# Forward pass of three hybrid token-mixing blocks over 1024 tokens

A Trainium2 kernel in Tile, and a series of changes to it. Each change is traced through the code, then its result is given.

The kernel runs three residual blocks in sequence on 1024 tokens of width 1024, each mixing tokens in several branches and adding projected results to the rows in `X`. Most weight products run on the tensor engine as three F32R passes (`mm3`) over high and low parts. Working rows come from one pool tag, `row`, with `ROW_BUFS = 34` slots, while weights rotate through the `big` pool and matmul outputs through two-deep PSUM tags `mm`, `tp` and `ax`. Branch results that must wait, such as `gated`, `mixd` and `yd`, pass through DRAM tiles, and `out_add` and `out_last` multiply mixed rows by host-packed 512-row parts of the output weights. Waits between engines and DMAs are generated from the traced reads and writes in code order, and a slot is reused once its tile's last accessor has finished.

## The inputs

The reference program's inputs, by name, type and shape:

~~~text
x: float32 [1, 1024, 1024]
norm_mix_g: float32 [1, 1024]
w_in: float32 [1, 1024, 2592]
w_a2_fwd: float32 [1, 16, 256]
b_a_fwd: float32 [1, 256]
w_a2_bwd: float32 [1, 16, 256]
b_a_bwd: float32 [1, 256]
gla_norm_g: float32 [1, 4, 128]
sgu_norm_g: float32 [1, 4, 128]
w_s: float32 [1, 4, 128, 128]
b_s: float32 [1, 4, 128]
w_out: float32 [1, 1024, 1024]
norm_mlp_g: float32 [1, 1024]
w_mlp1: float32 [1, 1024, 4096]
w_mlp2: float32 [1, 4096, 1024]
final_norm_g: float32 [1024]
ln_emb_g_2: float32 [1024]
ln_emb_b_2: float32 [1024]
w_in_2: float32 [1, 1024, 6688]
conv_w_2: float32 [1, 5, 1536]
conv_b_2: float32 [1, 1536]
A_log_fwd_2: float32 [1, 16]
A_log_bwd_2: float32 [1, 16]
dt_bias_fwd_2: float32 [1, 16]
dt_bias_bwd_2: float32 [1, 16]
D_skip_2: float32 [1, 16]
ssm_norm_g_2: float32 [1, 1024]
lambda_q1_2: float32 [1, 64]
lambda_k1_2: float32 [1, 64]
lambda_q2_2: float32 [1, 64]
lambda_k2_2: float32 [1, 64]
subln_g_2: float32 [1, 128]
w_out_2: float32 [1, 2048, 1024]
ln_g_2: float32 [1, 1024]
ln_b_2: float32 [1, 1024]
p_3: float32 [1, 1, 1024, 256]
ln_g_3: float32 [1, 1024]
w_in_3: float32 [1, 1024, 7168]
conv_w_3: float32 [1, 31, 1024]
conv_b_3: float32 [1, 1024]
cnorm_g_3: float32 [1, 1024]
cnorm_b_3: float32 [1, 1024]
w_pw2_3: float32 [1, 1024, 1024]
b_pw2_3: float32 [1, 1024]
lb_logits_3: float32 [2, 1024]
onorm_g_3: float32 [1, 1024]
w_out_3: float32 [1, 2048, 1024]
pe_norm_g_3: float32 [1, 1024]
w_pg_3: float32 [1, 1024, 1024]
w_pp_3: float32 [1, 256, 1024]
final_g_3: float32 [1024]
~~~

## The kernel

This version passes the check below. Parts that the changes do not touch are left out, as marked.

~~~python
import math
from contextlib import ExitStack
import numpy as np
import concourse.bass as bass
import concourse.tile as tile
from concourse import mybir
from concourse._compat import with_exitstack
from concourse.masks import make_identity
F32 = mybir.dt.float32
F32R = mybir.dt.float32r
BF16 = mybir.dt.bfloat16
U8 = mybir.dt.uint8
I32 = mybir.dt.int32
AF = mybir.ActivationFunctionType
OP = mybir.AluOpType
AX = mybir.AxisListType
PSUM = bass.MemoryType.PSUM
DRAM = bass.MemoryType.DRAM
S = 1024
NT = 8
ROW_BUFS = 34
LOW = 2000
A = 3
MAN = ('PE', 'DVE', 'Activation', 'Pool')
PCOLS = {}
# ... lines 26 to 34 left out
NPCOL = _n
class Kern:
    def __init__(self, ctx, tc, a):
# ... lines 38 to 41 left out
        self.cst = e(tc.tile_pool(name="cst", bufs=1))
        self.big = e(tc.tile_pool(name="big", bufs=2))
        self.rows = e(tc.tile_pool(name="rows", bufs=ROW_BUFS))
        self.sm = e(tc.tile_pool(name="sm", bufs=2))
        self.ps = e(tc.tile_pool(name="ps", bufs=2, space=PSUM))
        self.dr = e(tc.tile_pool(name="dr", bufs=1, space=DRAM))
        c = self.cst
        self.pv = c.tile([128, NPCOL], F32, name="pv")
        self.ident = c.tile([128, 128], F32, name="ident")
        make_identity(nc, self.ident)
    def consts(self):
        self.nc.sync.dma_start(self.pv, self.a["params"])
    def row(self, dt=F32, name="r", shape=(128, 1024)):
        return self.rows.tile(list(shape), dt, name=name, tag="row")
    def mm(self, shape=(128, 1024)):
        return self.ps.tile(list(shape), F32, name="mm", tag="mm")
    def tp(self, shape=(128, 4, 128)):
        return self.ps.tile(list(shape), F32, name="tp", tag="tp")
    def ax(self, shape=(128, 4, 128)):
        return self.ps.tile(list(shape), F32, name="ax", tag="ax")
    def small(self, shape, name, dt=F32, bufs=2):
        return self.sm.tile(list(shape), dt, name=name, tag=name, bufs=bufs)
    def p(self, name, i=0, n=1):
        o, w = PCOLS[name]
        return self.pv[:, o + i:o + i + n]
    def dram(self, name, shape, dt=F32):
        return self.dr.tile(list(shape), dt, name=name, tag=name)
# ... lines 69 to 74 left out
    def weights(self, src, shape):
        nc = self.nc
        low = nc.gpsimd if self.pool_low else nc.vector
        raw = self.big.tile([128, 2048], F32, name="wraw", tag="wraw")
        nc.sync.dma_start(raw, src)
        hi = self.big.tile([128, 2048], F32R, name="whi", tag="whi")
        lo = self.big.tile([128, 2048], F32R, name="wlo", tag="wlo")
        for s in (slice(0, 1024), slice(1024, 2048)):
            nc.scalar.copy(hi[:, s], raw[:, s])
            low.tensor_sub(lo[:, s], raw[:, s], hi[:, s].bitcast(F32))
        v = lambda t: t.rearrange("p (k c) -> p k c", k=shape[0])
        return v(hi), v(lo)
    def mm3(self, out, lhs, rhs, first=True, last=True):
        t = self.nc.tensor
        t.matmul(out, lhs[0], rhs[0], start=first, stop=False)
        t.matmul(out, lhs[0], rhs[1], start=False, stop=False)
        t.matmul(out, lhs[1], rhs[0], start=False, stop=last)
    def proj_t(self, w, j, hT, m=128):
        out = self.mm((m, 1024))
        nk = len(hT)
        for h in range(2):
            for k in range(nk):
                s = slice(h * 512, h * 512 + 512)
                c = slice(j * m, j * m + m)
                self.mm3(out[:, s], (w[0][:, k, c], w[1][:, k, c]), (hT[k][0][:, s], hT[k][1][:, s]),
                         k == 0, k == nk - 1)
        return out
    def proj_t2(self, w, hT, mid=None):
        out = [self.mm(), self.mm()]
        for h in range(2):
            if h and mid:
                mid()
            s = slice(h * 512, h * 512 + 512)
            for j in range(2):
                c = slice(j * 128, j * 128 + 128)
                for k in range(8):
                    self.mm3(out[j][:, s], (w[0][:, k, c], w[1][:, k, c]), (hT[k][0][:, s], hT[k][1][:, s]), k == 0, k == 7)
        return out
    def proj_n(self, w, hT, toks, n, out=None):
        if out is None:
            out = self.mm((128, len(toks), n))
        nk = len(hT)
        for i, t in enumerate(toks):
            s = slice(t * 128, t * 128 + 128)
            for k in range(nk):
                self.mm3(out[:, i], (hT[k][0][:, s], hT[k][1][:, s]), (w[0][:, k], w[1][:, k]),
                         k == 0, k == nk - 1)
        return out
    def split(self, src, name="h", pool=False):
        hi, lo = self.row(F32R, name + "h"), self.row(F32R, name + "l")
        self.nc.scalar.copy(hi, src)
        (self.nc.gpsimd if pool else self.nc.vector).tensor_sub(lo, src, hi.bitcast(F32))
        return hi, lo
    def rsqrt(self, ssq, shape, scale, eps, name="rs"):
        nc = self.nc
        if len(shape) > 2:
            r = self.row(name=name, shape=[128, 3] + shape[1:])
            v, y, t = r[:, 0], r[:, 1], r[:, 2]
        else:
            v, y, t = (self.small(shape, name + x) for x in "vyt")
        k, d = 0.703952253, 1.0 + 3.1e-7
        nc.vector.tensor_scalar(v, ssq, scale, eps, op0=OP.mult, op1=OP.add)
        nc.vector.tensor_scalar(y.bitcast(I32), v.bitcast(I32), 1, None, op0=OP.logical_shift_right)
        nc.vector.tensor_scalar(y.bitcast(I32), y.bitcast(I32), -1, 0x5F1FFFF9, op0=OP.mult, op1=OP.add)
        for c, e in ((-1.0, 2.38924456), (-0.5 * k ** 3 * d, 1.5 * k * d)):
            nc.vector.tensor_mul(t, y, y)
            nc.vector.scalar_tensor_tensor(t, t, c, v, op0=OP.mult, op1=OP.mult)
            nc.vector.scalar_tensor_tensor(y, t, e, y, op0=OP.add, op1=OP.mult)
        return y
    def rms_rows(self, X, t0, eps, out=None, n=2):
        rs = self.rms_stats(X, t0, eps, n)
        for i in range(n):
            self.nc.vector.tensor_scalar((out or X)[t0 + i], X[t0 + i], rs[:, i:i + 1], None, op0=OP.mult)
    def rms_stats(self, X, t0, eps, n=2):
        ssq = self.small([128, n], f"ssq{n}r", bufs=4)
        for i in range(n):
            self.nc.scalar.activation(self.sm.tile([128, 1024], BF16, name="junk", tag="cb"), X[t0 + i], AF.Square, accum_out=ssq[:, i:i + 1])
        return self.rsqrt(ssq, [128, n], 1.0 / 1024, eps, f"rs{n}r")
    def ln_stats(self, X, t0, eps, sums):
# ... lines 154 to 156 left out
        for i in range(2):
            self.nc.scalar.activation(self.sm.tile([128, 1024], BF16, name="junk", tag="cb"), X[t0 + i], AF.Square, bias=m[:, i:i + 1], accum_out=ssq[:, i:i + 1])
        return m, self.rsqrt(ssq, [128, 2], 1.0 / 1024, eps, "rs2r")
    def new_hT(self):
        return [(self.row(F32R, "hTh"), self.row(F32R, "hTl")) for _ in range(8)]
    def turn(self, hT, half, xn, g, b=None):
        nc = self.nc
        xn = xn[half * 4:half * 4 + 4]
        for k in range(8):
            p = self.tp()
            for i in range(4):
                nc.tensor.transpose(p[:, i], xn[i][:, k * 128:k * 128 + 128], self.ident)
            s = slice(half * 512, half * 512 + 512)
            hi, lo = hT[k][0][:, s], hT[k][1][:, s]
            pf = p.rearrange("p a b -> p (a b)")
            gc = self.p(g, k)
            if b is None:
                nc.scalar.activation(hi, pf, AF.Copy, scale=gc)
                nc.vector.scalar_tensor_tensor(lo, pf, gc, hi.bitcast(F32), op0=OP.mult, op1=OP.subtract)
            else:
                f = self.row(name="lnf", shape=(128, 512))
                nc.scalar.activation(f, pf, AF.Identity, bias=self.p(b, k), scale=gc)
                nc.scalar.copy(hi, f)
                nc.vector.tensor_sub(lo, f, hi.bitcast(F32))
    def load_rows(self, src, ts=range(8)):
        X = []
        for t in ts:
            r = self.row(name="X")
            self.nc.sync.dma_start(r, src[t * 128:t * 128 + 128])
            X.append(r)
        return X
    def out_add(self, X, mixT, wname, g0, banks=False):
        for c in range(2):
            w = self.weights(self.a[wname][g0, c], (4, 512))
            for t0 in range(0, 8, 2):
                if banks:
                    for t in (t0, t0 + 1):
                        p = (self.ax if t % 2 else self.tp)((128, 1, 512))
                        self.proj_n(w, mixT, (t,), 512, p)
                        x = X[t][:, c * 512:c * 512 + 512]
                        self.nc.vector.tensor_add(x, p[:, 0], x)
                    continue
                p = self.proj_n(w, mixT, (t0, t0 + 1), 512)
                for i in range(2):
                    x = X[t0 + i][:, c * 512:c * 512 + 512]
                    self.nc.vector.tensor_add(x, p[:, i], x)
    def out_last(self, X, mixT, wname, done, pre, sums=None):
        w = [self.weights(self.a[wname + "_l"][i], (2, 1024)) for i in range(2)]
        for ts, ks in ((range(4), range(4)), (range(4, 8), range(2)), (range(4, 8), range(2, 4))):
            for t in ts:
                p = self.mm()
                for c in range(2):
                    s = slice(c * 512, c * 512 + 512)
                    for k in ks:
                        m = mixT[k]
                        tc = slice(t * 128, t * 128 + 128)
                        self.mm3(p[:, s], (m[0][:, tc], m[1][:, tc]), (w[k // 2][0][:, k % 2, s], w[k // 2][1][:, k % 2, s]),
                                 k == ks[0], k == ks[-1])
                if ks[-1] == 3 and sums is not None:
                    self.nc.vector.scalar_tensor_tensor(X[t], p, 0.0, X[t], op0=OP.add, op1=OP.add, accum_out=sums[:, t:t + 1])
                else:
                    self.nc.vector.tensor_add(X[t], p, X[t])
                if ks[-1] == 3:
                    with self.tc.high_priority():
                        done(t)
            if ks[-1] == 1:
                self.first = pre()
    def mix_load(self, d, k0):
# ... lines 225 to 229 left out
        return out
    def mix_rows(self, d, k0):
        return [self.split(r, "mx") for r in self.mix_load(d, k0)]
    def gate2(self, p, out):
        t = self.row(name="gt")
        self.nc.scalar.activation(t, p, AF.Tanh, scale=0.5)
        self.nc.vector.scalar_tensor_tensor(out, t, 1.0, p, op0=OP.add, op1=OP.mult)
def block(f):
    def g(K, X):
        with K.tc.tile_pool(name=f.__name__, bufs=1) as K.blk:
            return f(K, X)
    return g
@block
def block1(K, X):
# ... lines 244 to 265 left out
    waf = K.blk.tile([128, 8, 32], F32, name="waf")
    nc.sync.dma_start(waf, a["w_a1"])
    wah, wal = (K.blk.tile([128, 8, 32], F32R, name=n) for n in ("wah", "wal"))
# ... lines 269 to 271 left out
    aT = K.blk.tile([32, 1024], F32, name="aT")
    nc.scalar.copy(aT, p)
    w2 = K.blk.tile([32, 4, 128], F32, name="w2a")
# ... lines 275 to 277 left out
    scm = K.blk.tile([128, 1024], BF16, name="scm")
# ... lines 279 to 284 left out
    mk = K.blk.tile([128, 2, 128], U8, name="mk1")
# ... lines 286 to 291 left out
    for dst, gi, sc in ((kd, 6, 1.0), (qd, 7, 0.125)):
        w = K.weights(a["w_in1"][gi], (8, 256))
        for j in range(2):
# ... lines 295 to 297 left out
            nc.sync.dma_start(dst[2 * j:2 * j + 2].rearrange("h d t -> (h d) t"), r)
    v3 = lambda t: t.rearrange("p (n c) -> p n c", c=64)
    def decays(h):
        e, m = K.row(name="le"), K.row(name="lm")
        for s in range(2):
            sl = slice(s * 512, s * 512 + 512)
            p = K.ax((128, 512))
            nc.tensor.matmul(p, w2[:, h], aT[:, sl], start=True, stop=True)
            nc.scalar.activation(e[:, sl], p, AF.Abs, bias=K.p("ba", h))
            nc.vector.tensor_scalar(m[:, sl], p, K.p("ba", h), 0.0, op0=OP.add, op1=OP.min)
        nc.scalar.activation(e, e, AF.Exp, scale=-1.0)
        nc.scalar.activation(e, e, AF.Ln, bias=1.0)
        nc.vector.tensor_sub(m, m, e)
        c = K.row(name="cum")
        nc.vector.tensor_tensor_scan(c[0:64], scm[0:64], m[0:64], 0.0, op0=OP.mult, op1=OP.add)
        nc.vector.tensor_tensor_scan(c[64:128, ::-1], scm[64:128, ::-1], m[64:128, ::-1], 0.0, op0=OP.mult, op1=OP.add)
        return c
    def gla_load(h):
        kk, qq, V = K.row(name="kk"), K.row(name="qq"), K.row(name="V", shape=(128, 8, 128))
        for u in range(2):
            nc.sync.dma_start(kk[64 * u:64 * u + 64], kd[h])
            nc.sync.dma_start(qq[64 * u:64 * u + 64], qd[h])
        nc.sync.dma_start(V, vd[h])
        return kk, qq, V
    def gla_prep(c, kk, qq):
        c3 = v3(c)
        cm, cl, dec = (K.small([128, 16], n) for n in ("cm", "cl", "dec"))
        nc.vector.tensor_copy(cm[0:64], c3[0:64, :, 32])
        nc.vector.tensor_copy(cm[64:128], c3[64:128, :, 31])
        nc.vector.tensor_copy(cl[0:64], c3[0:64, :, 63])
        nc.vector.tensor_copy(cl[64:128], c3[64:128, :, 0])
        nc.scalar.activation(dec, cl, AF.Exp, scale=1.0 / 16)
        qi, ki, kl = (K.row(name=n) for n in ("qi", "ki", "kl"))
        nc.vector.tensor_tensor(v3(kl), c3, cl[:, :, None].to_broadcast([128, 16, 64]), op=OP.subtract)
        nc.scalar.activation(kl, kl, AF.Exp, scale=-1.0 / 16)
        nc.vector.tensor_mul(kl, kl, kk)
        nc.vector.tensor_tensor(v3(qi), c3, cm[:, :, None].to_broadcast([128, 16, 64]), op=OP.subtract)
        nc.scalar.activation(ki, qi, AF.Exp, scale=-1.0 / 16)
        nc.vector.tensor_mul(ki, ki, kk)
        nc.scalar.activation(qi, qi, AF.Exp, scale=1.0 / 16)
        nc.vector.tensor_mul(qi, qi, qq)
        nc.scalar.activation(c, c, AF.Exp, scale=1.0 / 16)
        nc.gpsimd.tensor_mul(c, c, qq)
        return dec, qi, ki, kl
    def gla(h, qb, V, dec, qi, ki, kl):
        kn = K.row(name="kn", shape=(128, 8, 128))
        for half in range(2):
            p = K.tp()
            for i in range(4):
                t = half * 4 + i
                nc.tensor.transpose(p[:, i], kl[:, t * 128:t * 128 + 128], K.ident)
            nc.scalar.copy(kn[:, half * 4:half * 4 + 4], p)
        kv = [K.row(name="kv", shape=(128, 8, 128)) for _ in range(2)]
        for q in range(2):
            for u in range(2):
                p = K.ax()
                pr = slice(64 * u, 64 * u + 64)
                for i in range(4):
                    t = q * 4 + i
                    nc.tensor.matmul(p[:, i], kn[pr, t], V[pr, t], start=True, stop=True)
                nc.scalar.copy(kv[q][:, u::2], p)
        AT = K.row(name="AT", shape=(128, 8, 128))
        nc.gpsimd.memset(AT, 0.0)
        for half in range(2):
            for dr in range(2):
                p = K.ax()
                for i in range(4):
                    s = slice((half * 4 + i) * 128, (half * 4 + i) * 128 + 128)
                    pr = slice(64 * dr, 64 * dr + 64)
                    nc.tensor.matmul(p[:, i], ki[pr, s], qi[pr, s], start=True, stop=True)
                nc.vector.copy_predicated(AT[:, half * 4:half * 4 + 4], mk[:, dr:dr + 1].to_broadcast([128, 4, 128]), p)
        Si = [K.row(name="Si", shape=(128, 8, 128)) for _ in range(2)]
        at = lambda L, n: L[n // 8][:, n % 8]
        nc.gpsimd.memset(at(Si, 0)[0:64], 0.0)
        nc.gpsimd.memset(at(Si, 15)[64:128], 0.0)
        for n in range(15):
            f, b = slice(0, 64), slice(64, 128)
            m = 15 - n
            nc.vector.scalar_tensor_tensor(at(Si, n + 1)[f], at(Si, n)[f], dec[f, n:n + 1], at(kv, n)[f], op0=OP.mult, op1=OP.add)
            nc.vector.scalar_tensor_tensor(at(Si, m - 1)[b], at(Si, m)[b], dec[b, m:m + 1], at(kv, m)[b], op0=OP.mult, op1=OP.add)
        on = K.row(name="on", shape=(128, 8, 128))
        for half in range(2):
            p = K.ax()
            for i in range(4):
                t = half * 4 + i
                nc.tensor.matmul(p[:, i], AT[:, t], V[:, t], start=True, stop=False, skip_group_check=True)
                for u in range(2):
                    n = 2 * t + u
                    nc.tensor.matmul(p[64 * u:64 * u + 64, i], qb[:, n * 64:n * 64 + 64], at(Si, n), start=False, stop=True, skip_group_check=True)
            nc.scalar.copy(on[:, half * 4:half * 4 + 4], p)
        sq = K.row(name="osq", shape=(128, 8, 128))
        nc.gpsimd.tensor_mul(sq, on, on)
        ssq = K.small([128, 8], "ssq8")
        nc.vector.tensor_reduce(ssq, sq, axis=AX.X, op=OP.add)
        rs = K.rsqrt(ssq, [128, 8], 1.0 / 128, 1e-6, "rs8")
        nc.vector.tensor_tensor(on, on, rs[:, :, None].to_broadcast([128, 8, 128]), op=OP.mult)
        return on
    def gla_out(h, on, gt):
        for half in range(2):
            p = K.tp()
            for i in range(4):
                nc.tensor.transpose(p[:, i], on[:, half * 4 + i], K.ident)
            s = slice(half * 512, half * 512 + 512)
            nc.vector.scalar_tensor_tensor(gt[:, s], p.rearrange("p a b -> p (a b)"), hg[:, h:h + 1], gt[:, s], op0=OP.mult, op1=OP.mult)
        return gt
    def gates(g):
        w = K.weights(a["w_in1"][4 + g], (8, 256))
        for j in range(2):
            p = K.proj_t(w, j, hT)
            r = K.row(name="g1")
            K.gate2(p, r)
            nc.sync.dma_start(gated[2 * g + j], r)
    wsT = K.blk.tile([128, 4, 128], F32, name="wsT")
    nc.sync.dma_start(wsT, a["wsT"])
    bsB = K.blk.tile([128, 4, 128], F32, name="bsB")
    K.bcast_row("bs", 512, dst=bsB.rearrange("p a b -> p (a b)"))
    sv = [K.row(name="sv", shape=(128, 2, 512)) for _ in range(4)]
    def sgu_v(g):
        w = K.weights(a["w_in1"][g], (8, 256))
        for q in range(2):
            p = K.proj_n(w, hT, range(q * 4, q * 4 + 4), 256)
            for i in range(2):
                nc.scalar.activation(sv[q * 2 + i][:, :, g * 256:g * 256 + 256], p[:, 2 * i:2 * i + 2], AF.Gelu)
    def sgu_norm():
        for r in range(4):
            f = sv[r].rearrange("p a (g c) -> p (a g) c", g=4)
            sq = K.row(name="svsq", shape=(128, 8, 128))
            nc.gpsimd.tensor_mul(sq, f, f)
            ssq = K.small([128, 8], "ssq8")
            nc.vector.tensor_reduce(ssq, sq, axis=AX.X, op=OP.add)
            rs = K.rsqrt(ssq, [128, 8], 1.0 / 128, 1e-6, "rs8")
            nc.vector.tensor_tensor(f, f, rs[:, :, None].to_broadcast([128, 8, 128]), op=OP.mult)
    def sgu(n):
        w = K.weights(a["w_in1"][2 + n], (8, 256))
        for j in range(2):
            g = 2 * n + j
            p = K.proj_t(w, j, hT)
            su = K.row(name="su")
            nc.scalar.activation(su, p, AF.Gelu)
            mx = K.row(name="sgu")
            for h in range(2):
                p = K.ax()
                for i in range(4):
                    t = h * 4 + i
                    nc.tensor.matmul(p[:, i], sv[t // 2][:, t % 2, g * 128:g * 128 + 128], wsT[:, g], start=True, stop=True)
                o = mx[:, h * 512:h * 512 + 512]
                nc.vector.scalar_tensor_tensor(o.rearrange("p (a b) -> p a b", a=4), p, K.p("sgug", g),
                                               bsB[:, g:g + 1].to_broadcast([128, 4, 128]), op0=OP.mult, op1=OP.add)
            nc.gpsimd.tensor_mul(mx, mx, su)
            nc.sync.dma_start(mixd[4 + g], mx)
    C, L, o, mix, G = [None] * 4, [None] * 4, [None] * 4, [], []
    def decay(h):
        C[h] = decays(h)
    def load(h):
        L[h] = gla_load(h)
    def run(h):
        P = gla_prep(C[h], *L[h][:2])
        o[h] = gla(h, C[h], L[h][2], *P)
        C[h] = L[h] = None
    def end(h):
        mix.append(gla_out(h, o[h], G.pop()))
        o[h] = None
    def gate_load(h):
        G.append(K.row(name="gl"))
        nc.sync.dma_start(G[-1], gated[h])
    decay(0)
    load(0)
    decay(1)
    gates(0)
    run(0)
    load(1)
    sgu_v(0)
    gate_load(0)
    end(0)
    decay(2)
    run(1)
    load(2)
    sgu_v(1)
    sgu_norm()
    gate_load(1)
    end(1)
    run(2)
    gates(1)
    decay(3)
    load(3)
    gate_load(2)
    end(2)
    sgu(0)
    run(3)
    gate_load(3)
    sgu(1)
    X = K.load_rows(a["x"])
    end(3)
    K.out_add(X, [K.split(m, "mx") for m in mix], "w_out1", 0)
    mix = K.mix_rows(mixd, 4)
    xn = {}
    def done(t):
        if t == 5:
            K.turn(hT, 0, [xn[i] for i in range(4)], "nmlp")
        if t % 2:
            for i in (t - 1, t):
                xn[i] = K.row(name="xn")
            K.rms_rows(X, t - 1, 1e-6, xn)
    def mlp1(u):
        return K.weights(a["w_mlp1"][u], (8, 256))
    del hT
    hT = K.new_hT()
    K.out_last(X, mix, "w_out1", done, lambda: mlp1(0))
    K.dbg("x_mix", X)
    del mix
    for g in range(8):
        h1 = []
        for u in range(2):
            w = mlp1(2 * g + u) if g + u else K.first
            first = K.proj_t2(w, hT, lambda: K.turn(hT, 1, [xn.pop(i, None) for i in range(8)], "nmlp")) if g + u == 0 else None
            for j in range(2):
                p = first[j] if first else K.proj_t(w, j, hT)
                r, s = K.row(name="mr"), K.row(name="ms")
                hi, lo = K.row(F32R, "m1h"), K.row(F32R, "m1l")
                nc.scalar.activation(r, p, AF.Relu)
                nc.vector.scalar_tensor_tensor(s, p, 0.0, r, op0=OP.max, op1=OP.mult)
                nc.scalar.activation(hi, r, AF.Square)
                nc.vector.tensor_sub(lo, s, hi.bitcast(F32))
                h1.append((hi, lo))
        if g < 7:
            K.out_add(X, h1, "w_mlp2", g, banks=True)
    del hT
    return X, h1
ALPHA = 2.0 ** 0.25
LAM_INIT = 0.8 - 0.6 * math.exp(0.0)
def token_sums(K, sq, ones):
    p = K.ax((128, 8, 1))
    for t in range(8):
        K.nc.tensor.matmul(p[:, t], sq[:, t * 128:t * 128 + 128], ones[:, 0:1], start=True, stop=True)
    return p[:, :, 0]
# ... lines 533 to 538 left out
def block2(K, X):
# ... lines 540 to 546 left out
    sums = K.blk.tile([128, 8], F32, name="sums")
    hT = K.new_hT()
    def done(t):
        if t == 5:
            K.turn(hT, 0, X, "leg", "leb")
        if t % 2:
            rs = K.rms_stats(X, t - 1, 1e-6)
            for i in range(2):
                x = X[t - 1 + i]
                nc.vector.scalar_tensor_tensor(x, x, rs[:, i:i + 1], gB, op0=OP.mult, op1=OP.mult, accum_out=sums[:, t - 1 + i:t + i])
            m, rs = K.ln_stats(X, t - 1, 1e-5, sums[:, t - 1:t + 1])
            for i in range(2):
                x = X[t - 1 + i]
                nc.vector.tensor_scalar(x, x, m[:, i:i + 1], rs[:, i:i + 1], op0=OP.add, op1=OP.mult)
# ... lines 561 to 569 left out
    cwh = K.blk.tile([128, 72], F32, name="cwh")
# ... lines 571 to 573 left out
    BN = [K.row(name="BN", shape=(128, 4, 2, 128)) for _ in range(2)]
# ... lines 575 to 611 left out
    sb = lambda n: K.blk.tile([128, 8, 32], F32, name=n)
    dt, acs, dec, wst, eac = sb("dt"), sb("acs"), sb("dec"), sb("wst"), sb("eac")
    waf = K.blk.tile([128, 8, 32], F32, name="waf")
    nc.sync.dma_start(waf, a["w_dt"])
    wah, wal = (K.blk.tile([128, 8, 32], F32R, name=n) for n in ("wah", "wal"))
# ... lines 617 to 624 left out
    pb = K.blk.tile([128, 32 + 32 + 16], F32, name="pb")
# ... lines 626 to 649 left out
    tri = K.blk.tile([128, 2, 128], F32, name="tri")
    nc.vector.tensor_scalar(tri[:, 0], jp, 0.0, None, op0=OP.is_ge)
    nc.vector.tensor_scalar(tri[:, 1], jp, 0.0, None, op0=OP.is_le)
    ones = K.blk.tile([128, 128], F32, name="ones")
# ... lines 654 to 696 left out
    sg = K.blk.tile([128, 1], F32, name="sgl")
# ... lines 698 to 700 left out
    lam = K.blk.tile([128, 2], F32, name="lam")
# ... lines 702 to 704 left out
    nlam = K.blk.tile([128, 1], F32, name="nlam")
    nc.vector.scalar_tensor_tensor(nlam, lam[:, 1:2], -LAM_INIT, lam[:, 0:1], op0=OP.add, op1=OP.subtract)
    dist = K.blk.tile([128, 1920], mybir.dt.float16, name="dist")
# ... lines 708 to 752 left out
    ssg = K.blk.tile([128, 8], F32, name="ssg")
    nc.vector.tensor_scalar(ssg, K.p("ssg", 0, 8), 0.5, None, op0=OP.mult)
    def ssd_chunk(c):
# ... lines 756 to 785 left out
        for g in range(2):
            M = []
            for d in range(2):
                R = K.row(name="R", shape=(128, 8, 128))
# ... lines 790 to 824 left out
    def load_ops(h):
        out, raw, parts = [], [], []
        def loads():
            for r in range(2):
                if h:
                    t = K.big.tile([128, 2, 1024], F32, name="qk", tag="wlo")
# ... lines 831 to 842 left out
        def key(r):
            out[r] += K.split(raw[r][1], "K", pool=True)
        def value():
            v = K.row(name="vv", shape=(128, 8, 128))
            nc.sync.dma_start(v, vd[h])
            out.append(v)
# ... lines 849 to 877 left out
    def exps(i, r):
        h, qt = divmod(i, 8)
        e, mn = E[i][r]
        nc.scalar.activation(e, e, AF.Exp, scale=-1.0, bias=mn, accum_out=Zs[h][:, qt, r:r + 1])
    def combine(i):
        h, qt = divmod(i, 8)
        e0, e1 = (x[0] for x in E.pop(i))
        Z = K.small([128, 1], "Z", bufs=4)
# ... lines 886 to 897 left out
    def turn(i, s):
        if i % 2 == 0 and s == 0:
            wT[i // 2] = K.big.tile([128, 8, 256], F32, name="wT", tag="whi")
        p = K.tp()
        for b in range(4):
            kt = s * 4 + b
            nc.tensor.transpose(p[:, b], W[i][:, kt * 128:kt * 128 + 128], K.ident)
        if s:
            del W[i]
        nc.scalar.copy(wT[i // 2][:, s * 4:s * 4 + 4, i % 2 * 128:i % 2 * 128 + 128], p)
# ... lines 908 to 943 left out
    with K.tc.manual_schedule(engines={getattr(mybir.EngineType, e) for e in MAN}):
        scores(0, 0)
        for i in range(64 + A + 12):
            if i == 58:
                X = K.load_rows(hd.rearrange("t p c -> (t p) c"))
# ... lines 949 to 992 left out
def block3(K, X):
# ... lines 994 to 999 left out
    sums = K.blk.tile([128, 8], F32, name="sums3")
    hT = K.new_hT()
    def done(t):
        if t == 5:
            K.turn(hT, 0, X, "ln3")
        if t % 2:
            m, rs = K.ln_stats(X, t - 1, 1e-5, sums[:, t - 1:t + 1])
            for i in range(2):
                x = X[t - 1 + i]
                nc.vector.scalar_tensor_tensor(x, x, m[:, i:i + 1], gB, op0=OP.add, op1=OP.mult)
                nc.vector.scalar_tensor_tensor(x, x, rs[:, i:i + 1], bB, op0=OP.mult, op1=OP.add)
                nc.sync.dma_start(xd[t - 1 + i], x)
            K.rms_rows(X, t - 1, 1e-6)
    K.out_last(X, mix, "w_out2", done, lambda: K.weights(a["w_c"][0], (8, 256)), sums)
    del mix
    lbt = K.blk.tile([128, 4, 8], F32, name="lbt")
    l0, l1 = K.p("lb", 0, 8), K.p("lb", 8, 8)
# ... lines 1017 to 1024 left out
    ong = K.blk.tile([128, 8], F32, name="ong")
    nc.vector.tensor_scalar(ong, K.p("on", 0, 8), 0.25, None, op0=OP.mult)
    ctr = K.blk.tile([128, 128], F32, name="ctr")
    nc.vector.tensor_scalar(ctr, K.ident, 1.0 / 128, None, op0=OP.subtract)
    ones = K.blk.tile([128, 32], F32, name="ones3")
    nc.gpsimd.memset(ones, 1.0)
    lvm = K.blk.tile([128, 6, 512], U8, name="lvm")
    def level_masks():
        jx, js, jt = (K.row(name=n, shape=(128, 512)) for n in ("jx", "js", "jt"))
        for l in range(6):
            m = 1 << l
            nb = 64 // m
            nc.gpsimd.iota(jx.rearrange("p (a b c) -> p a b c", a=8, b=nb), pattern=[[0, 8], [2 * m, nb], [0, m]], base=0,
                           channel_multiplier=-1, allow_small_or_imprecise_dtypes=True)
            nc.vector.tensor_scalar(js, jx, 0.0, None, op0=OP.is_le)
            nc.vector.tensor_scalar(jt, jx, float(-m), None, op0=OP.is_gt)
            nc.vector.tensor_tensor(lvm[:, l], js, jt, op=OP.mult)
    def conv_in(j, mid=None):
        w = K.weights(a["w_c"][j], (8, 256)) if j else K.first
        pv, pg = K.proj_t2(w, hT, mid)
        v = K.row(name="cv3")
        nc.scalar.activation(v, pg, AF.Sigmoid)
        nc.vector.tensor_mul(v, pv, v)
        wc = lambda i: K.p("cw3", 31 * j + i)
        y = K.row(name="cy3")
        with K.tc.high_priority(offset=-LOW):
            nc.scalar.activation(y, v, AF.Identity, scale=wc(30), bias=K.p("cb3", j))
            for i in range(30):
                o = 30 - i
                nc.vector.scalar_tensor_tensor(y[:, o:], v[:, :1024 - o], wc(i), y[:, o:], op0=OP.mult, op1=OP.add)
        return y
    def conv_out(j, y):
        sq = K.row(name="csq")
        for s in range(2):
            p = K.ax((128, 512))
            sl = slice(s * 512, s * 512 + 512)
            nc.tensor.matmul(p, ctr, y[:, sl], start=True, stop=True)
            nc.scalar.copy(y[:, sl], p)
            nc.scalar.activation(sq[:, sl], p, AF.Square)
        rs = K.rsqrt(token_sums(K, sq, ones), [128, 8], 1.0 / 128, 1e-6, "rs8")
        for hf in range(2):
            sl = slice(hf * 512, hf * 512 + 512)
            nc.vector.tensor_tensor(y[:, sl], spread(K, rs, hf), y[:, sl], op=OP.mult)
        nc.scalar.activation(y, y, AF.Identity, scale=K.p("cng", j), bias=K.p("cnb", j))
        nc.scalar.activation(sq, y, AF.Tanh, scale=0.5)
        nc.vector.scalar_tensor_tensor(y, sq, 1.0, y, op0=OP.add, op1=OP.mult)
        nc.sync.dma_start(yd[j], y)
    def gate_group(name, g, dst):
        w = K.weights(a[name][g], (8, 256))
        for j in range(2):
            p = K.proj_t(w, j, hT)
            r = K.row(name="g3")
            K.gate2(p, r)
            nc.sync.dma_start(dst[2 * g + j], r)
    def hgrn_v(g, w=None, qs=(0, 1)):
        w = w or K.weights(a["w_hi"][g], (8, 256))
        V = [K.row(name="v3", shape=(128, 4, 2, 128)) for q in qs]
        for q in qs:
            p = K.proj_n(w, hT, range(q * 4, q * 4 + 4), 256)
            nc.scalar.copy(V[q - qs[0]].rearrange("p a b c -> p (a b c)"), p.rearrange("p a b -> p (a b)"))
        return V
    def hgrn(h, V):
        vt = lambda t: V[t // 4][:, t % 4, h % 2]
        w = K.weights(a["w_hqf"][h], (8, 256))
        p = K.proj_t(w, 0, hT)
        q = K.row(name="q3")
# ... lines 1091 to 1097 left out
        AT = K.row(name="AT3", shape=(128, 8, 128))
        for half in range(2):
            p = K.ax()
            for i in range(4):
                s = slice((half * 4 + i) * 128, (half * 4 + i) * 128 + 128)
                nc.tensor.matmul(p[:, i], k[:, s], q[:, s], start=True, stop=True)
            nc.vector.tensor_tensor(AT[:, half * 4:half * 4 + 4], p, K.ident[:, None, :].to_broadcast([128, 4, 128]), op=OP.mult)
        nc.gpsimd.memset(G, 1.0)
# ... lines 1106 to 1134 left out
        for qq in range(2):
            for u in range(2):
                p = K.ax()
                pr = slice(64 * u, 64 * u + 64)
                for i in range(4):
                    t = qq * 4 + i
                    nc.tensor.matmul(p[:, i], kn[pr, t], vt(t)[pr], start=True, stop=True)
                nc.scalar.copy(kv[qq][:, u::2], p)
        at = lambda L, n: L[n // 8][:, n % 8]
        for n in range(1, 15):
            nc.vector.scalar_tensor_tensor(at(kv, n), at(kv, n - 1), F[:, n * 64 + 63:n * 64 + 64], at(kv, n), op0=OP.mult, op1=OP.add)
        on = K.row(name="on3", shape=(128, 8, 128))
        for half in range(2):
            p = K.ax()
            for i in range(4):
                t = half * 4 + i
                nc.tensor.matmul(p[:, i], AT[:, t], vt(t), start=True, stop=False, skip_group_check=True)
                for u in range(2):
                    n = 2 * t + u
                    if n:
                        nc.tensor.matmul(p[64 * u:64 * u + 64, i], q[:, n * 64:n * 64 + 64], at(kv, n - 1), start=False, stop=True, skip_group_check=True)
            nc.scalar.copy(on[:, half * 4:half * 4 + 4], p)
        sq = K.row(name="sq3", shape=(128, 8, 128))
        nc.scalar.activation(sq, on, AF.Square)
        ssq = K.small([128, 8], "ssq8")
        nc.vector.tensor_reduce(ssq, sq, axis=AX.X, op=OP.add)
        rs = K.rsqrt(ssq, [128, 8], 0.25 / 128, 1e-6, "rs8")
        nc.vector.tensor_tensor(on, on, rs[:, :, None].to_broadcast([128, 8, 128]), op=OP.mult)
        return on
    def hgrn_out(h, on):
        gt = K.row(name="gl3")
        nc.sync.dma_start(gt, hgd[h])
        mx = K.row(name="mx3")
        for half in range(2):
            p = K.tp()
            for i in range(4):
                nc.tensor.transpose(p[:, i], on[:, half * 4 + i], K.ident)
            s = slice(half * 512, half * 512 + 512)
            nc.vector.scalar_tensor_tensor(mx[:, s], p.rearrange("p a b -> p (a b)"), ong[:, h:h + 1], gt[:, s], op0=OP.mult, op1=OP.mult)
        nc.sync.dma_start(mixd[h], mx)
    V = [K.row(name="v3", shape=(128, 4, 2, 128))]
    def mid():
        w = K.weights(a["w_hi"][0], (8, 256))
        for i in range(2):
            p = K.ax((128, 2, 256))
            K.proj_n(w, hT, (2 * i, 2 * i + 1), 256, p)
            nc.scalar.copy(V[0][:, 2 * i:2 * i + 2].rearrange("p a b c -> p (a b c)"), p.rearrange("p a b -> p (a b)"))
        K.turn(hT, 1, X, "ln3")
        V.append(w)
    for g in range(4):
        y0 = conv_in(2 * g, None if g else mid)
        if g:
            hgrn_out(2 * g - 1, o)
        V = hgrn_v(g) if g else V[:1] + hgrn_v(0, V[1], (1,))
        if not g:
            level_masks()
        gate_group("w_hg", g, hgd)
        if g:
            conv_out(2 * g - 1, y1)
        o = hgrn(2 * g, V)
        y1 = conv_in(2 * g + 1)
        hgrn_out(2 * g, o)
        if g < 3:
            gate_group("w_cg", g, cgd)
        conv_out(2 * g, y0)
        o = hgrn(2 * g + 1, V)
    gate_group("w_cg", 3, cgd)
    del hT, V
    mix = K.mix_rows(mixd, 0)
    X = K.load_rows(xd.rearrange("t p c -> (t p) c"))
    conv_out(7, y1)
    K.out_add(X, mix, "w_out3", 2)
    hgrn_out(7, o)
    del mix
    yT = []
    for j in range(8):
        r = K.row(name="yr")
        nc.sync.dma_start(r, yd[j])
        yT.append(K.split(r, "y"))
    for g in range(4):
        w = K.weights(a["w_pw2"][g], (8, 256))
        if g == 3:
            mix = K.mix_rows(mixd, 4)
        for j in range(2):
            b = 2 * g + j
            p = K.proj_t(w, j, yT)
            r, gt = K.row(name="pw"), K.row(name="pwg")
            nc.sync.dma_start(gt, cgd[b])
            nc.scalar.activation(r, p, AF.Identity, scale=0.5, bias=K.p("bpw", b))
            nc.vector.scalar_tensor_tensor(r, r, 0.5, gt, op0=OP.mult, op1=OP.mult)
            nc.sync.dma_start(yd[b], r)
    del yT
    K.out_add(X, mix, "w_out3", 3)
    K.out_add(X, K.mix_rows(yd, 0), "w_out3", 0)
    mix = K.mix_rows(yd, 4)
    hT = K.new_hT()
    xn = {}
    def done(t):
        if t == 5:
            K.turn(hT, 0, [xn[i] for i in range(4)], "peg")
        if t % 2:
            for i in (t - 1, t):
                xn[i] = K.row(name="xn")
            K.rms_rows(X, t - 1, 1e-6, xn)
    def pg(g):
        return K.weights(a["w_pg"][g], (8, 256))
    K.out_last(X, mix, "w_out3", done, lambda: pg(0))
    del mix
    wp, pT = [], []
    def gate(w, q):
        s = K.row(name="pgs", shape=(128, 4, 256))
        nc.scalar.activation(s, K.proj_n(w, hT, range(q * 4, q * 4 + 4), 256), AF.Sigmoid)
        return s
    def embed(p, t, cs):
        for k in range(2):
            K.mm3(p, (pT[k][0][:, t * 128:t * 128 + 128], pT[k][1][:, t * 128:t * 128 + 128]),
                  (wp[k][0][:, cs], wp[k][1][:, cs]), k == 0, k == 1)
# ... lines 1252 to 1263 left out
    for l, src in ((wp, "w_pp"), (pT, "pT")):
        r = K.big.tile([128, 2, 1024], F32, name="wpp", tag="wraw")
# ... lines 1266 to 1274 left out
    gB = K.bcast_row("final_g3", 1024, dst=K.big.tile([128, 1024], F32, name="gB3", tag="wraw"))
# ... lines 1276 to 1292 left out
def _cols(w, order, n=256):
    w = w.reshape(8, 128, w.shape[-1])
    return np.ascontiguousarray(np.stack([w[:, :, c:c + n].transpose(1, 0, 2).reshape(128, 8 * n) for c in order]))
def _rows4(w):
    g = w.shape[0] // 512
    w = w.reshape(g, 4, 128, 2, 512)
    return np.ascontiguousarray(w.transpose(0, 3, 2, 1, 4).reshape(g, 2, 128, 2048))
def _rows2(w):
    return np.ascontiguousarray(w.reshape(2, 2, 128, 1024).transpose(0, 2, 1, 3).reshape(2, 128, 2048))
def _kcol(v):
    return v.reshape(-1, 128).T
def layout(i):
# ... lines 1305 to 1309 left out
    o["w_a1"] = np.ascontiguousarray(w[:, 1536:1568].reshape(8, 128, 32).transpose(1, 0, 2))
    o["w_a2f"] = np.ascontiguousarray(i["w_a2_fwd"][0].reshape(16, 4, 64))
    o["w_a2b"] = np.ascontiguousarray(i["w_a2_bwd"][0].reshape(16, 4, 64))
    o["wsT"] = np.ascontiguousarray(i["w_s"][0].transpose(2, 0, 1))
    o["bs"] = np.ascontiguousarray(i["b_s"][0].reshape(-1))
    o["w_out1"] = _rows4(i["w_out"][0])
    o["w_out1_l"] = _rows2(i["w_out"][0][512:1024])
    o["w_mlp1"] = _cols(i["w_mlp1"][0], range(0, 4096, 256))
    o["w_mlp2"] = _rows4(i["w_mlp2"][0])
    o["w_mlp2_l"] = _rows2(i["w_mlp2"][0][3584:4096])
    o["final_norm_g"] = np.ascontiguousarray(i["final_norm_g"])
    w = i["w_in_2"][0]
    o["w_z"] = _cols(w, range(0, 1024, 256))
# ... lines 1323 to 1326 left out
    o["w_out2"] = _rows4(i["w_out_2"][0])
    o["w_out2_l"] = _rows2(i["w_out_2"][0][1536:2048])
    o["ln_emb_g"], o["ln_emb_b"] = i["ln_emb_g_2"], i["ln_emb_b_2"]
    o["dt_bias"] = np.concatenate([i["dt_bias_fwd_2"][0], i["dt_bias_bwd_2"][0]])
# ... lines 1331 to 1338 left out
    o["w_hqf"] = np.ascontiguousarray(np.stack([
        np.concatenate([w[:, c:c + 128], w[:, c + 1024:c + 1152]], 1).reshape(8, 128, 256).transpose(1, 0, 2).reshape(128, 2048)
        for c in range(3072, 4096, 128)]))
    o["w_cg"] = _cols(w, range(2048, 3072, 256))
    o["w_hi"] = _cols(w, range(5120, 6144, 256))
    o["w_hg"] = _cols(w, range(6144, 7168, 256))
    o["w_pw2"] = _cols(i["w_pw2_3"][0], range(0, 1024, 256))
    o["w_out3"] = _rows4(i["w_out_3"][0])
    o["w_out3_l"] = _rows2(i["w_out_3"][0][512:1024])
    o["w_pg"] = _cols(i["w_pg_3"][0], range(0, 1024, 256))
    o["w_pp"] = np.ascontiguousarray(i["w_pp_3"][0].reshape(2, 128, 1024))
    o["pT"] = np.ascontiguousarray(i["p_3"][0, 0].T.reshape(2, 128, 1024))
    o["final_g3"] = np.ascontiguousarray(i["final_g_3"])
    pc = {
        "nm": _kcol(i["norm_mix_g"][0]),
# ... lines 1354 to 1359 left out
        "subln": i["subln_g_2"][0].reshape(128, 1), "ssg": _kcol(i["ssm_norm_g_2"][0]),
        "ln3": _kcol(i["ln_g_3"][0]),
        "cw3": i["conv_w_3"][0].T.reshape(8, 128, 31).transpose(1, 0, 2).reshape(128, 248),
        "cb3": _kcol(i["conv_b_3"][0]), "cng": _kcol(i["cnorm_g_3"][0]), "cnb": _kcol(i["cnorm_b_3"][0]),
        "bpw": _kcol(i["b_pw2_3"][0]),
        "lb": np.concatenate([_kcol(i["lb_logits_3"][0]), _kcol(i["lb_logits_3"][1])], 1),
        "on": _kcol(i["onorm_g_3"][0]), "peg": _kcol(i["pe_norm_g_3"][0]),
    }
    o["params"] = np.ascontiguousarray(np.concatenate([pc[n] for n in PCOLS], 1))
    return o
@with_exitstack
def tile_three_blocks(ctx, tc, a):
    K = Kern(ctx, tc, a)
    K.dbg = lambda name, X: None
    X = block1(K, None)
    X = block2(K, X)
    block3(K, X)
def kernel(**inputs):
# ... lines 1378 to 1381 left out
    for name, v in layout(inputs).items():
        v = np.ascontiguousarray(v)
        arrays[f"in_{name}_dram"] = v
        a[name] = nc.dram_tensor(f"in_{name}_dram", v.shape, mybir.dt.from_np(v.dtype), kind="ExternalInput").ap()
    a["out"] = nc.dram_tensor("out_0_dram", (S, 1024), F32, kind="ExternalOutput").ap()
# ... lines 1387 to 1391 left out
~~~

## The check

Each version is built for the chip and then run in the instruction-level simulator with its race detector on. The run must end, and the outputs must be finite and agree with the reference within bounds. A version can fail by a data race (a PSUM bank conflict among them), a semaphore race, a deadlock, NaN or inf, wrong values, a read of memory that it has not written, or a refusal by the build. The simulator fills memory that was never written with NaN and refuses most reads of bytes that still belong to an earlier tile. Tile gives a tile its slot at its first write; tiles of one tag take their slots in the order in which the code first writes them, while other ready work may be reordered; a deadlock over slots is found when the kernel is built.

## Change 1, to the kernel above

~~~diff
--- before.py
+++ after.py
@@ -1313,7 +1313,7 @@
     o["wsT"] = np.ascontiguousarray(i["w_s"][0].transpose(2, 0, 1))
     o["bs"] = np.ascontiguousarray(i["b_s"][0].reshape(-1))
     o["w_out1"] = _rows4(i["w_out"][0])
-    o["w_out1_l"] = _rows2(i["w_out"][0][512:1024])
+    o["w_out1_l"] = _rows2(i["w_out"][0][0:512])
     o["w_mlp1"] = _cols(i["w_mlp1"][0], range(0, 4096, 256))
     o["w_mlp2"] = _rows4(i["w_mlp2"][0])
     o["w_mlp2_l"] = _rows2(i["w_mlp2"][0][3584:4096])
@@ -1344,7 +1344,7 @@
     o["w_hg"] = _cols(w, range(6144, 7168, 256))
     o["w_pw2"] = _cols(i["w_pw2_3"][0], range(0, 1024, 256))
     o["w_out3"] = _rows4(i["w_out_3"][0])
-    o["w_out3_l"] = _rows2(i["w_out_3"][0][512:1024])
+    o["w_out3_l"] = _rows2(i["w_out_3"][0][1536:2048])
     o["w_pg"] = _cols(i["w_pg_3"][0], range(0, 1024, 256))
     o["w_pp"] = np.ascontiguousarray(i["w_pp_3"][0].reshape(2, 128, 1024))
     o["pT"] = np.ascontiguousarray(i["p_3"][0, 0].T.reshape(2, 128, 1024))
~~~

The change packs `w_out1_l` from rows 0:512 of `w_out` and `w_out3_l` from rows 1536:2048 of `w_out_3`, leaving the device code as it is. Two things are to be checked: whether the rows in `w_out1_l` belong to the `mixd` rows 4 to 7 given to block1's `out_last`, and whether those in `w_out3_l` belong to the `yd` rows 4 to 7 given to block3's.

`_rows2` reshapes a 512-row slice to `(2, 2, 128, 1024)`, so `w[k // 2][0][:, k % 2, s]` in `out_last` holds rows 128k to 128k+127 of that slice. In block1 the four heads appended by `end` go to `out_add` with part 0 of `w_out1`, which `_rows4` makes rows 0 to 511. `sgu` stores its groups with `nc.sync.dma_start(mixd[4 + g], mx)`, which places them at feature rows 512 to 1023. With `i["w_out"][0][0:512]` each of them meets the weights of head k instead: rows 0 to 511 are applied twice, and rows 512 to 1023 of `w_out` never.

In block3, `mixd` rows 0 to 3 and 4 to 7 use parts 2 and 3, and `yd` rows 0 to 3 use part 0. `out_last` gets `yd` rows 4 to 7, which need rows 512 to 1023. It now receives rows 1536 to 2047, already used by part 3. That is a second fault, met after block1 has spoiled `X`.

Shapes, slots and waits are unchanged, so the run ends with finite but wrong sums.

Verdict: it gives wrong values.

Result: the version gave wrong values.

~~~text
output 0 (1, 1024, 1024): relative error 1.255e+00 (under 2e-2 is asked for); farthest at (0, 989, 175): 83.3612060546875 for -53.7286491394043
~~~

## Change 2, to the kernel above

~~~diff
--- before.py
+++ after.py
@@ -445,21 +445,19 @@
                                                bsB[:, g:g + 1].to_broadcast([128, 4, 128]), op0=OP.mult, op1=OP.add)
             nc.gpsimd.tensor_mul(mx, mx, su)
             nc.sync.dma_start(mixd[4 + g], mx)
-    C, L, o, mix, G = [None] * 4, [None] * 4, [None] * 4, [], []
+    C, L, o, mix = [None] * 4, [None] * 4, [None] * 4, []
     def decay(h):
         C[h] = decays(h)
     def load(h):
         L[h] = gla_load(h)
     def run(h):
         P = gla_prep(C[h], *L[h][:2])
-        o[h] = gla(h, C[h], L[h][2], *P)
+        o[h] = gla(h, C[h], L[h][2], *P), K.row(name="gl")
+        nc.sync.dma_start(o[h][1], gated[h])
         C[h] = L[h] = None
     def end(h):
-        mix.append(gla_out(h, o[h], G.pop()))
+        mix.append(gla_out(h, *o[h]))
         o[h] = None
-    def gate_load(h):
-        G.append(K.row(name="gl"))
-        nc.sync.dma_start(G[-1], gated[h])
     decay(0)
     load(0)
     decay(1)
@@ -467,24 +465,20 @@
     run(0)
     load(1)
     sgu_v(0)
-    gate_load(0)
     end(0)
     decay(2)
     run(1)
     load(2)
     sgu_v(1)
     sgu_norm()
-    gate_load(1)
     end(1)
     run(2)
     gates(1)
     decay(3)
     load(3)
-    gate_load(2)
     end(2)
     sgu(0)
     run(3)
-    gate_load(3)
     sgu(1)
     X = K.load_rows(a["x"])
     end(3)
@@ -1155,13 +1149,11 @@
                         nc.tensor.matmul(p[64 * u:64 * u + 64, i], q[:, n * 64:n * 64 + 64], at(kv, n - 1), start=False, stop=True, skip_group_check=True)
             nc.scalar.copy(on[:, half * 4:half * 4 + 4], p)
         sq = K.row(name="sq3", shape=(128, 8, 128))
-        nc.scalar.activation(sq, on, AF.Square)
+        nc.gpsimd.tensor_mul(sq, on, on)
         ssq = K.small([128, 8], "ssq8")
         nc.vector.tensor_reduce(ssq, sq, axis=AX.X, op=OP.add)
         rs = K.rsqrt(ssq, [128, 8], 0.25 / 128, 1e-6, "rs8")
         nc.vector.tensor_tensor(on, on, rs[:, :, None].to_broadcast([128, 8, 128]), op=OP.mult)
-        return on
-    def hgrn_out(h, on):
         gt = K.row(name="gl3")
         nc.sync.dma_start(gt, hgd[h])
         mx = K.row(name="mx3")
@@ -1183,38 +1175,31 @@
         V.append(w)
     for g in range(4):
         y0 = conv_in(2 * g, None if g else mid)
-        if g:
-            hgrn_out(2 * g - 1, o)
         V = hgrn_v(g) if g else V[:1] + hgrn_v(0, V[1], (1,))
         if not g:
             level_masks()
         gate_group("w_hg", g, hgd)
         if g:
             conv_out(2 * g - 1, y1)
-        o = hgrn(2 * g, V)
+        hgrn(2 * g, V)
         y1 = conv_in(2 * g + 1)
-        hgrn_out(2 * g, o)
-        if g < 3:
-            gate_group("w_cg", g, cgd)
+        gate_group("w_cg", g, cgd)
         conv_out(2 * g, y0)
-        o = hgrn(2 * g + 1, V)
-    gate_group("w_cg", 3, cgd)
-    del hT, V
-    mix = K.mix_rows(mixd, 0)
-    X = K.load_rows(xd.rearrange("t p c -> (t p) c"))
+        hgrn(2 * g + 1, V)
     conv_out(7, y1)
-    K.out_add(X, mix, "w_out3", 2)
-    hgrn_out(7, o)
-    del mix
     yT = []
     for j in range(8):
         r = K.row(name="yr")
         nc.sync.dma_start(r, yd[j])
         yT.append(K.split(r, "y"))
+    X = []
+    mixT = []
+    for t in range(8):
+        r = K.row(name="X")
+        nc.sync.dma_start(r, xd[t])
+        X.append(r)
     for g in range(4):
         w = K.weights(a["w_pw2"][g], (8, 256))
-        if g == 3:
-            mix = K.mix_rows(mixd, 4)
         for j in range(2):
             b = 2 * g + j
             p = K.proj_t(w, j, yT)
@@ -1223,10 +1208,10 @@
             nc.scalar.activation(r, p, AF.Identity, scale=0.5, bias=K.p("bpw", b))
             nc.vector.scalar_tensor_tensor(r, r, 0.5, gt, op0=OP.mult, op1=OP.mult)
             nc.sync.dma_start(yd[b], r)
-    del yT
-    K.out_add(X, mix, "w_out3", 3)
-    K.out_add(X, K.mix_rows(yd, 0), "w_out3", 0)
-    mix = K.mix_rows(yd, 4)
+    for part in range(3):
+        K.out_add(X, K.mix_rows(yd if part < 2 else mixd, (part % 2) * 4), "w_out3", part)
+    mix = K.mix_rows(mixd, 4)
+    del hT, yT, mixT
     hT = K.new_hT()
     xn = {}
     def done(t):
@@ -1344,7 +1329,7 @@
     o["w_hg"] = _cols(w, range(6144, 7168, 256))
     o["w_pw2"] = _cols(i["w_pw2_3"][0], range(0, 1024, 256))
     o["w_out3"] = _rows4(i["w_out_3"][0])
-    o["w_out3_l"] = _rows2(i["w_out_3"][0][512:1024])
+    o["w_out3_l"] = _rows2(i["w_out_3"][0][1536:2048])
     o["w_pg"] = _cols(i["w_pg_3"][0], range(0, 1024, 256))
     o["w_pp"] = np.ascontiguousarray(i["w_pp_3"][0].reshape(2, 128, 1024))
     o["pT"] = np.ascontiguousarray(i["p_3"][0, 0].T.reshape(2, 128, 1024))
~~~

The change loads block1's gate row inside `run`, folds `hgrn_out` into `hgrn`, and reorders block3's output projections with `w_out3_l` repacked. Two things are to be checked: whether every part of `w_out3` and `w_out3_l` meets the `yd` or `mixd` rows it was packed for, and whether each `gated[h]` has been written by `gates` before `run(h)` reads it.

`_rows4` makes part n of `w_out3` rows 512n to 512n+511. The loop `for part in range(3):` gives part 0 `yd` rows 0 to 3, part 1 `yd` rows 4 to 7, and part 2 `mixd` rows 0 to 3. `out_last` then takes `mixd` rows 4 to 7 with `w_out3_l`, now rows 1536 to 2047. All four quarters meet their own features, so this place holds.

`gates(g)` stores `gated[2 * g + j]` for j in 0 and 1. `gates(0)` therefore writes `gated[0]` and `gated[1]`, and `gates(1)` writes `gated[2]` and `gated[3]`. `run(h)` now issues `nc.sync.dma_start(o[h][1], gated[h])`. The calls stand in the order `gates(0)`, `run(0)`, `run(1)`, `run(2)`, `gates(1)`, `run(3)`.

Heads 0, 1 and 3 read after their writer. `run(2)` reads `gated[2]` before `gates(1)` is traced, so the dependency found makes the later store wait for this load, and nothing makes the load wait for a store. It fetches 128 × 1024 elements of DRAM that were never written, which the simulator holds as NaN.

Verdict: it produces NaN or inf.

Result: the version produced NaN or inf.

~~~text
NonfiniteError: gated1_98 has 131072 nan elements, 100%
~~~

## Change 3, to the kernel above

~~~diff
--- before.py
+++ after.py
@@ -1155,13 +1155,11 @@
                         nc.tensor.matmul(p[64 * u:64 * u + 64, i], q[:, n * 64:n * 64 + 64], at(kv, n - 1), start=False, stop=True, skip_group_check=True)
             nc.scalar.copy(on[:, half * 4:half * 4 + 4], p)
         sq = K.row(name="sq3", shape=(128, 8, 128))
-        nc.scalar.activation(sq, on, AF.Square)
+        nc.gpsimd.tensor_mul(sq, on, on)
         ssq = K.small([128, 8], "ssq8")
         nc.vector.tensor_reduce(ssq, sq, axis=AX.X, op=OP.add)
         rs = K.rsqrt(ssq, [128, 8], 0.25 / 128, 1e-6, "rs8")
         nc.vector.tensor_tensor(on, on, rs[:, :, None].to_broadcast([128, 8, 128]), op=OP.mult)
-        return on
-    def hgrn_out(h, on):
         gt = K.row(name="gl3")
         nc.sync.dma_start(gt, hgd[h])
         mx = K.row(name="mx3")
@@ -1183,38 +1181,31 @@
         V.append(w)
     for g in range(4):
         y0 = conv_in(2 * g, None if g else mid)
-        if g:
-            hgrn_out(2 * g - 1, o)
         V = hgrn_v(g) if g else V[:1] + hgrn_v(0, V[1], (1,))
         if not g:
             level_masks()
         gate_group("w_hg", g, hgd)
         if g:
             conv_out(2 * g - 1, y1)
-        o = hgrn(2 * g, V)
+        hgrn(2 * g, V)
         y1 = conv_in(2 * g + 1)
-        hgrn_out(2 * g, o)
-        if g < 3:
-            gate_group("w_cg", g, cgd)
+        gate_group("w_cg", g, cgd)
         conv_out(2 * g, y0)
-        o = hgrn(2 * g + 1, V)
-    gate_group("w_cg", 3, cgd)
-    del hT, V
-    mix = K.mix_rows(mixd, 0)
-    X = K.load_rows(xd.rearrange("t p c -> (t p) c"))
+        hgrn(2 * g + 1, V)
     conv_out(7, y1)
-    K.out_add(X, mix, "w_out3", 2)
-    hgrn_out(7, o)
-    del mix
     yT = []
     for j in range(8):
         r = K.row(name="yr")
         nc.sync.dma_start(r, yd[j])
         yT.append(K.split(r, "y"))
+    X = []
+    mixT = []
+    for t in range(8):
+        r = K.row(name="X")
+        nc.sync.dma_start(r, xd[t])
+        X.append(r)
     for g in range(4):
         w = K.weights(a["w_pw2"][g], (8, 256))
-        if g == 3:
-            mix = K.mix_rows(mixd, 4)
         for j in range(2):
             b = 2 * g + j
             p = K.proj_t(w, j, yT)
@@ -1223,10 +1214,10 @@
             nc.scalar.activation(r, p, AF.Identity, scale=0.5, bias=K.p("bpw", b))
             nc.vector.scalar_tensor_tensor(r, r, 0.5, gt, op0=OP.mult, op1=OP.mult)
             nc.sync.dma_start(yd[b], r)
-    del yT
-    K.out_add(X, mix, "w_out3", 3)
-    K.out_add(X, K.mix_rows(yd, 0), "w_out3", 0)
-    mix = K.mix_rows(yd, 4)
+    for part in range(3):
+        K.out_add(X, K.mix_rows(yd if part < 2 else mixd, (part % 2) * 4), "w_out3", part)
+    mix = K.mix_rows(mixd, 4)
+    del hT, yT, mixT
     hT = K.new_hT()
     xn = {}
     def done(t):
~~~

The change folds `hgrn_out` into `hgrn`, squares `on` on `nc.gpsimd`, and reorders block3's output projections so that `out_last` receives `mixd` rows 4 to 7. Two things are to be checked: whether the rows of `w_out_3` that `layout` packs into `w_out3_l` belong to those `mixd` rows, and whether `yT`, `X` and the later `hT` obtain their slots within `ROW_BUFS`.

The loop over `part` passes `yd` rows 0 to 3 to part 0, `yd` rows 4 to 7 to part 1, and `mixd` rows 0 to 3 to part 2. By `_rows4` these are rows 0 to 511, 512 to 1023 and 1024 to 1535 of `w_out_3`. What is left for `out_last` is `mix = K.mix_rows(mixd, 4)`, whose features belong to rows 1536 to 2047. `layout` still packs `_rows2(i["w_out_3"][0][512:1024])`. Heads 4 to 7 are thus multiplied by convolution weights: rows 512 to 1023 are used twice and rows 1536 to 2047 not at all.

The slots hold. The old `hT` is last read inside `hgrn(7, V)`. After it, `yT` takes 16 rows, `X` 8, and `r` with `gt` 2, which is 26. At `done(5)` the first two `mix` pairs have had their last reader, so `X` 8, `mix` 4, `xn` 4 and the new `hT` 16 make 32 of 34.

The kernel therefore runs to its end on written data, and `X` carries a finite but wrong projection into the output.

Verdict: it gives wrong values.

Result: the version gave wrong values.

~~~text
output 0 (1, 1024, 1024): relative error 7.239e-01 (under 2e-2 is asked for); farthest at (0, 622, 151): 19.272912979125977 for -74.57003021240234
~~~

## Change 4, to the kernel above

~~~diff
--- before.py
+++ after.py
@@ -1155,13 +1155,11 @@
                         nc.tensor.matmul(p[64 * u:64 * u + 64, i], q[:, n * 64:n * 64 + 64], at(kv, n - 1), start=False, stop=True, skip_group_check=True)
             nc.scalar.copy(on[:, half * 4:half * 4 + 4], p)
         sq = K.row(name="sq3", shape=(128, 8, 128))
-        nc.scalar.activation(sq, on, AF.Square)
+        nc.gpsimd.tensor_mul(sq, on, on)
         ssq = K.small([128, 8], "ssq8")
         nc.vector.tensor_reduce(ssq, sq, axis=AX.X, op=OP.add)
         rs = K.rsqrt(ssq, [128, 8], 0.25 / 128, 1e-6, "rs8")
         nc.vector.tensor_tensor(on, on, rs[:, :, None].to_broadcast([128, 8, 128]), op=OP.mult)
-        return on
-    def hgrn_out(h, on):
         gt = K.row(name="gl3")
         nc.sync.dma_start(gt, hgd[h])
         mx = K.row(name="mx3")
@@ -1183,38 +1181,31 @@
         V.append(w)
     for g in range(4):
         y0 = conv_in(2 * g, None if g else mid)
-        if g:
-            hgrn_out(2 * g - 1, o)
         V = hgrn_v(g) if g else V[:1] + hgrn_v(0, V[1], (1,))
         if not g:
             level_masks()
         gate_group("w_hg", g, hgd)
         if g:
             conv_out(2 * g - 1, y1)
-        o = hgrn(2 * g, V)
+        hgrn(2 * g, V)
         y1 = conv_in(2 * g + 1)
-        hgrn_out(2 * g, o)
-        if g < 3:
-            gate_group("w_cg", g, cgd)
+        gate_group("w_cg", g, cgd)
         conv_out(2 * g, y0)
-        o = hgrn(2 * g + 1, V)
-    gate_group("w_cg", 3, cgd)
-    del hT, V
-    mix = K.mix_rows(mixd, 0)
-    X = K.load_rows(xd.rearrange("t p c -> (t p) c"))
+        hgrn(2 * g + 1, V)
     conv_out(7, y1)
-    K.out_add(X, mix, "w_out3", 2)
-    hgrn_out(7, o)
-    del mix
     yT = []
     for j in range(8):
         r = K.row(name="yr")
         nc.sync.dma_start(r, yd[j])
         yT.append(K.split(r, "y"))
+    X = []
+    mixT = []
+    for t in range(8):
+        r = K.row(name="X")
+        nc.sync.dma_start(r, xd[t])
+        X.append(r)
     for g in range(4):
         w = K.weights(a["w_pw2"][g], (8, 256))
-        if g == 3:
-            mix = K.mix_rows(mixd, 4)
         for j in range(2):
             b = 2 * g + j
             p = K.proj_t(w, j, yT)
@@ -1223,10 +1214,10 @@
             nc.scalar.activation(r, p, AF.Identity, scale=0.5, bias=K.p("bpw", b))
             nc.vector.scalar_tensor_tensor(r, r, 0.5, gt, op0=OP.mult, op1=OP.mult)
             nc.sync.dma_start(yd[b], r)
-    del yT
-    K.out_add(X, mix, "w_out3", 3)
-    K.out_add(X, K.mix_rows(yd, 0), "w_out3", 0)
-    mix = K.mix_rows(yd, 4)
+    for part in range(3):
+        K.out_add(X, K.mix_rows(yd if part < 2 else mixd, (part % 2) * 4), "w_out3", part)
+    mix = K.mix_rows(mixd, 4)
+    del hT, yT, mixT
     hT = K.new_hT()
     xn = {}
     def done(t):
@@ -1344,7 +1335,7 @@
     o["w_hg"] = _cols(w, range(6144, 7168, 256))
     o["w_pw2"] = _cols(i["w_pw2_3"][0], range(0, 1024, 256))
     o["w_out3"] = _rows4(i["w_out_3"][0])
-    o["w_out3_l"] = _rows2(i["w_out_3"][0][512:1024])
+    o["w_out3_l"] = _rows2(i["w_out_3"][0][1536:2048])
     o["w_pg"] = _cols(i["w_pg_3"][0], range(0, 1024, 256))
     o["w_pp"] = np.ascontiguousarray(i["w_pp_3"][0].reshape(2, 128, 1024))
     o["pT"] = np.ascontiguousarray(i["p_3"][0, 0].T.reshape(2, 128, 1024))
~~~

The change folds `hgrn_out` into `hgrn`, moves block3's `mixd` projections after those of `yd`, and packs `w_out3_l` from rows 1536:2048. Two things are to be checked: whether the `row` tiles live across `yT`, `X`, `mix` and the new `hT` fit in `ROW_BUFS`, and whether each `out_add` part and `out_last` pairs its weights with the matching `yd` or `mixd` rows.

`hgrn(7, V)` is the last reader of the old `hT`, so its 16 rows are free before `yT` is built. `yT` then takes 16 rows, `X` 8, and the `w_pw2` loop 2 for `r` and `gt`: 26 of 34. Each `mix_rows` needs four loaded rows and eight split rows beside `X`, which is 20. `out_last` reads `mix` 0 and 1 for all tokens before its final pass, so when `done(5)` first writes the new `hT` the holders are `X` 8, `mix` 4, `xn` 4 and `hT` 16, which is 32. In the loop over `g`, the folded-in `gt` and `mx` stand beside `hT` 16, `V` 2, one `y` and `on`, which is 22. Each of these first writes finds a slot.

By `_rows4`, part n is rows 512n to 512n+511. Parts 0 and 1 receive `yd` rows 0 to 3 and 4 to 7, and part 2 receives `mixd` rows 0 to 3. `out_last` receives `mixd` rows 4 to 7 with rows 1536 to 2047.

`hgrn` now stores `mixd[h]` itself for h from 0 to 7, and every `yd[b]` is rewritten by the `w_pw2` loop, all before these loads. The square on `nc.gpsimd` touches only SBUF rows.

Verdict: it passes the check.

Result: the version passed the check.

## Change 5, on top of change 4

~~~diff
--- before.py
+++ after.py
@@ -392,7 +392,9 @@
         rs = K.rsqrt(ssq, [128, 8], 1.0 / 128, 1e-6, "rs8")
         nc.vector.tensor_tensor(on, on, rs[:, :, None].to_broadcast([128, 8, 128]), op=OP.mult)
         return on
-    def gla_out(h, on, gt):
+    def gla_out(h, on):
+        gt = K.row(name="gl")
+        nc.sync.dma_start(gt, gated[h])
         for half in range(2):
             p = K.tp()
             for i in range(4):
@@ -445,46 +447,34 @@
                                                bsB[:, g:g + 1].to_broadcast([128, 4, 128]), op0=OP.mult, op1=OP.add)
             nc.gpsimd.tensor_mul(mx, mx, su)
             nc.sync.dma_start(mixd[4 + g], mx)
-    C, L, o, mix, G = [None] * 4, [None] * 4, [None] * 4, [], []
-    def decay(h):
+    C, L, o, mix = [None] * 4, [None] * 4, [None] * 4, []
+    def start(h):
         C[h] = decays(h)
-    def load(h):
         L[h] = gla_load(h)
     def run(h):
         P = gla_prep(C[h], *L[h][:2])
         o[h] = gla(h, C[h], L[h][2], *P)
         C[h] = L[h] = None
     def end(h):
-        mix.append(gla_out(h, o[h], G.pop()))
+        mix.append(gla_out(h, o[h]))
         o[h] = None
-    def gate_load(h):
-        G.append(K.row(name="gl"))
-        nc.sync.dma_start(G[-1], gated[h])
-    decay(0)
-    load(0)
-    decay(1)
+    start(0)
     gates(0)
     run(0)
-    load(1)
+    start(1)
     sgu_v(0)
-    gate_load(0)
     end(0)
-    decay(2)
     run(1)
-    load(2)
+    start(2)
     sgu_v(1)
     sgu_norm()
-    gate_load(1)
     end(1)
     run(2)
     gates(1)
-    decay(3)
-    load(3)
-    gate_load(2)
+    start(3)
     end(2)
     sgu(0)
     run(3)
-    gate_load(3)
     sgu(1)
     X = K.load_rows(a["x"])
     end(3)
~~~

The change moves the gate row's load into `gla_out` and merges `decay` and `load` into `start`, which for heads 1 to 3 runs between the preceding head's `run` and `end`. Two things are to be checked: whether `gates` has written `gated[h]` before `gla_out(h, ...)` loads it, and whether the rows first written by `start` and `gla_out` can get slots of tag `row` in the new order.

`gates(0)` stores `gated[0]` and `gated[1]`, and `gates(1)` stores `gated[2]` and `gated[3]`. `gla_out` now issues `nc.sync.dma_start(gt, gated[h])`, and it is called only from `end(h)`. `end(0)` and `end(1)` come after `gates(0)`; `end(2)` and `end(3)` come after `gates(1)`. Each load is traced behind its store, so it gets a wait on that store's completion.

`start(h)` leaves four rows: `c`, `kk`, `qq` and `V`. `run(h)` holds at most seven of its own: those four with `kl`, `qi`, `ki`, and later `c`, `V`, `qi`, `ki`, `kn` and two `kv`. The fullest moment is `run(3)`: `hT` 16, `sv` 4 and three finished `gl` rows make 23, plus 7 is 30 of 34.

When `end(2)` first writes its `gl`, the holders are `hT` 16, `sv` 4, two older `gl`, `on` 1 and the four rows of `start(3)`, so the new one is the 28th. `start(3)` itself, with `c`, `kk`, `qq` and `V` beside 23 held rows, reaches 27. Every request is met by releases that stand earlier in the code.

Verdict: it passes the check.

Result: the version passed the check.
